# A change to a kernel

A Trainium2 kernel in Tile. Each change is traced through the code before it is run; then its result is given, and at the end why.

## The inputs

From the reference program:

~~~python
D_MODEL = 1024
BATCH = 1
SEQ = 1024
DEPTH = 1
MIX_WIDTH = D_MODEL
SB_HEADS = 8
SB_HEAD_DIM = 64
SB_WIDTH = SB_HEADS * SB_HEAD_DIM
SB_SCALE = SB_HEAD_DIM ** -0.5
MLA_HEADS = 4
QK_NOPE = 128
QK_ROPE = 64
V_DIM = 128
Q_LORA = 256
KV_LORA = 128
MLA_WIDTH = MLA_HEADS * V_DIM
MLA_SCALE = (QK_NOPE + QK_ROPE) ** -0.5
ROPE_BASE = 10000.0
IN_COLS = 3 * SB_WIDTH + Q_LORA + KV_LORA + QK_ROPE
D_FF = 4 * D_MODEL
BLOCK_Q = 128
NORM_EPS = 1e-6
_first_inputs = first_inputs
_narrow_inputs = first_inputs
MEM_LEN = 256
BRANCH_WIDTH = 512
N_BRANCHES = 5
GDN_HEADS = 4
GDN_HEAD_DIM = 128
GDN_CONV = 4
GDN_CHUNK = 64
CONF_WIDTH = 31
SWA_Q_HEADS = 8
SWA_KV_HEADS = 2
SWA_HEAD_DIM = 64
WINDOW = 128
REL_BUCKETS = 32
REL_MAX_DIST = 128
LRU_BLOCKS = 8
LRU_BLOCK_W = BRANCH_WIDTH // LRU_BLOCKS
LRU_CONV = 4
LRU_C = 8.0
XATTN_HEADS = 4
XATTN_HEAD_DIM = BRANCH_WIDTH // XATTN_HEADS
IN_COLS_2 = sum(SPLIT_SIZES)
_first_inputs_2 = second_inputs
def setup_inputs(seed=0):
    out = dict(first_inputs(seed))
    for name, value in second_inputs(seed + 1).items():
        if name != "x":
            out[name + "_2"] = value
    return out
def setup_inputs(seed=0):
    import zlib
    import numpy as np
    out = dict(_drawn_inputs(seed))
    spreads = {}
    factors = {'g_pre_2': 3.256,
     'g_post_2': 6.338,
     'b_in_2': 7.649,
     'a_log_2': 3.627,
     'a_dt_bias_2': 2.75,
     'a_norm_g_2': 26.596,
     'b_dw_b_2': 2.77,
     'b_ln_g_2': 29.917,
     'b_ln_b_2': 32.864,
     'c_sinks_2': 200.0,
     'rel_bias_2': 200.0,
     'd_conv_b_2': 62.376,
     'd_w_a_2': 64.0,
     'd_b_a_2': 64.0,
     'd_w_x_2': 64.0,
     'd_b_x_2': 42.896,
     'd_lambda_2': 56.408,
     'g_mem_2': 4.809,
     'd_conv_w_2': 8.0}
    for name, (base, spread) in spreads.items():
        noise = np.random.default_rng([zlib.crc32(name.encode()), seed]).standard_normal(out[name].shape)
        drawn = base * np.exp(spread * noise) if base else spread * noise
        out[name] = __import__('jax').numpy.asarray(drawn.astype(out[name].dtype))
    for name, factor in factors.items():
        out[name] = (out[name] * factor).astype(out[name].dtype)
    return out
~~~

## The kernel

This version passes the check below. Parts that the changes do not touch are left out, as marked.

~~~python
import itertools
import math
from contextlib import ExitStack
import numpy as np
import concourse.bass as bass
import concourse.tile as tile
from concourse import mybir
from concourse.masks import make_identity
from concourse._compat import with_exitstack
F32 = mybir.dt.float32
F32R = mybir.dt.float32r
I32 = mybir.dt.int32
AF = mybir.ActivationFunctionType
ALU = mybir.AluOpType
AX = mybir.AxisListType
PSUM = bass.MemoryType.PSUM
DRAM = bass.MemoryType.DRAM
P = 128
S = 1024
D = 1024
NT = S // P
EPS = 1e-6
NEG = -1.0e30
def f(ap):
    return ap.bitcast(F32)
class K:
    def __init__(self, ctx, tc, I):
        self.tc, self.nc, self.I, self.ctx = tc, tc.nc, I, ctx
        nc = self.nc
        pool = lambda name, bufs, **k: ctx.enter_context(tc.tile_pool(name=name, bufs=bufs, **k))
        self.cp = pool("cp", 1)
        self.a16 = pool("a16", 4)
        self.st = pool("st", 4)
        self.dram = pool("dram", 1, space=DRAM)
        self.n = 0
        self.ident = self.cp.tile([P, P], F32, name="ident")
        make_identity(nc, self.ident)
        self.zero1 = self.cp.tile([P, 1], F32, name="zero1")
        nc.gpsimd.memset(self.zero1, 0.0)
        self.mhalf = self.cp.tile([P, 8], F32, name="mhalf")
        nc.gpsimd.memset(self.mhalf, -0.5)
    def weights(self, es, raw, hi, lo):
        for name, bufs in (("wraw", raw), ("wh", hi), ("wl", lo)):
            setattr(self, name, es.enter_context(self.tc.tile_pool(name=self.nm(name), bufs=bufs, reuse_waits="tile")))
    def psum(self, es, nb, ns, nf=0):
        pool = lambda name, bufs: es.enter_context(self.tc.tile_pool(name=self.nm(name), bufs=bufs, space=PSUM,
                                                                     reuse_waits="tile"))
        self.ps_b = pool("ps_b", nb) if nb else None
        self.ps_s = pool("ps_s", ns)
        self.ps_f = pool("ps_f", nf) if nf else None
    def nm(self, base):
        self.n += 1
        return f"{base}_{self.n}"
    def big(self):
        return self.ps_b.tile([P, 1024], F32, tag="pb", name=self.nm("pb"))
    def small(self):
        return self.ps_s.tile([P, 512], F32, tag="ps", name=self.nm("ps"))
    def wide(self):
        return self.ps_f.tile([P, 512], F32, tag="pf", name=self.nm("pf"))
    def half16(self, dt=F32R):
        return self.a16.tile([P, 8, 512], dt, tag="a", name=self.nm("a"))
    def bcast(self, pool, src, n, name, **k):
        t = pool.tile([P, n], F32, name=name, **k)
        self.nc.scalar.dma_start(out=t, in_=src.to_broadcast([P, n]))
        return t
    def wsplit(self, src, kk, n):
        nc = self.nc
        raw = self.wraw.tile([P, 1024], F32, tag="raw", name=self.nm("raw"))
        hi = self.wh.tile([P, 1024], F32R, tag="hi", name=self.nm("whi"))
        lo = self.wl.tile([P, 1024], F32R, tag="lo", name=self.nm("wlo"))
        m = kk * n
        nc.sync.dma_start(out=raw[:, :m].rearrange("p (k n) -> p k n", k=kk), in_=src)
        nc.scalar.copy(hi[:, :m], raw[:, :m])
        nc.vector.tensor_sub(lo[:, :m], raw[:, :m], f(hi[:, :m]))
        v = lambda t: t[:, :m].rearrange("p (k n) -> p k n", k=kk)
        return v(hi), v(lo)
    def split(self, src, hi, lo):
        self.nc.scalar.copy(hi, src)
        self.nc.vector.tensor_sub(lo, src, f(hi))
    def mm3(self, out, lh, ll, rh, rl, start, stop):
        mm = self.nc.tensor.matmul
        mm(out, lhsT=lh, rhs=rh, start=start, stop=False)
        mm(out, lhsT=lh, rhs=rl, start=False, stop=False)
        mm(out, lhsT=ll, rhs=rh, start=False, stop=stop)
    def proj_t(self, src, kk, m, act):
        hi, lo = self.wsplit(src, kk, m)
        return self.proj_w(hi, lo, kk, m, act)
    def proj_w(self, hi, lo, kk, m, act):
        ps = self.big()
        for half in range(2):
            ah, al = act(half)
            for k in range(kk):
                self.mm3(ps[:m, half * 512:half * 512 + 512], hi[:, k, :], lo[:, k, :],
                         ah[:, k, :], al[:, k, :], k == 0, k == kk - 1)
        return ps
    def proj_halves(self, src, kk, m, act, done):
        hi, lo = self.wsplit(src, kk, m)
        for half in range(2):
            ps = self.small()
            ah, al = act(half)
            for k in range(kk):
                self.mm3(ps[:m], hi[:, k, :], lo[:, k, :], ah[:, k, :], al[:, k, :], k == 0, k == kk - 1)
            done(ps, slice(half * 512, half * 512 + 512))
    def rstd(self, ss, n, width):
        nc = self.nc
        r = self.st.tile([P, 8], F32, tag="rstd", name=self.nm("rstd"))
        nc.gpsimd.tensor_scalar(r[:, :width], ss, 1.0 / n, EPS, ALU.mult, ALU.add)
        nc.gpsimd.tensor_tensor(r[:, :width], r[:, :width], self.mhalf[:, :width], op=ALU.pow)
        return r[:, :width]
    def sumsq(self, src, acc, junk):
        self.nc.scalar.activation(junk, src, AF.Square, accum_out=acc)
    def row_rstd(self, src, junk, n=1024):
        ss = self.st.tile([P, 1], F32, tag="ss", name=self.nm("ss"))
        self.sumsq(src, ss, junk)
        return self.rstd(ss, n, 1)
    def to_t(self, src, t, halves, k0=0, nk=8):
        nc = self.nc
        hi, lo = halves[t // 4]
        c = (t % 4) * P
        for j in range(0, nk, 4):
            m = min(4, nk - j)
            pt = self.small()
            for i in range(m):
                nc.tensor.transpose(pt[:, i * P:(i + 1) * P], src[:, (j + i) * P:(j + i + 1) * P], self.ident)
            v = pt[:, :m * P].rearrange("p (k n) -> p k n", k=m)
            self.split(v, hi[:, k0 + j:k0 + j + m, c:c + P], lo[:, k0 + j:k0 + j + m, c:c + P])
def weave(main, fill, ratio):
    due = 0.0
    for _ in main:
        due += ratio
        while due >= 1.0:
            due -= 1.0
            if next(fill, True) is True:
                due = -1e9
def mix(*parts):
    gens, counts = list(parts[::2]), parts[1::2]
    order = sorted(((i + 0.5) / n, g) for g, n in enumerate(counts) for i in range(n))
    for _, g in order:
        if next(gens[g], True) is not True:
            yield
    for g in gens:
        yield from g
def drain(gen):
    for _ in gen:
        pass
def wt(w, c0, n, k0=0, kk=8):
    return w[k0 * P:(k0 + kk) * P, c0:c0 + n].rearrange("(k p) n -> p k n", p=P)
def col(v, n):
    return v.rearrange("(k p) -> p k", p=P)
def rope_tables(k, pool):
    nc, I = k.nc, k.I
    posi = pool.tile([P, NT], I32, name="posi")
    nc.scalar.dma_start(out=posi, in_=I["positions"].rearrange("o (t p) -> p (o t)", p=P))
    pos = pool.tile([P, NT], F32, name="pos")
    nc.vector.tensor_copy(pos, posi)
    inv = k.bcast(pool, I["inv_freq"], 32, "inv")
    cs = []
    for nm_, quarter in (("cos", 0.25), ("sin", 0.0)):
        ang = pool.tile([P, NT, 32], F32, name="ang" + nm_)
        nc.vector.tensor_tensor(ang, pos.unsqueeze(2).to_broadcast([P, NT, 32]),
                                inv.unsqueeze(1).to_broadcast([P, NT, 32]), op=ALU.mult)
        r = pool.tile([P, NT, 32], F32, name="rnd" + nm_)
        nc.vector.tensor_scalar(r, ang, 1.0 / (2 * math.pi), quarter, ALU.mult, ALU.add)
        nc.vector.tensor_scalar(r, r, 12582912.0, None, ALU.add)
        nc.vector.tensor_scalar(r, r, 12582912.0, None, ALU.subtract)
        for part in TWO_PI:
            nc.vector.scalar_tensor_tensor(ang, r, -part, ang, ALU.mult, ALU.add)
        nc.vector.tensor_scalar(ang, ang, quarter * 2 * math.pi, None, ALU.add)
        nc.vector.tensor_scalar(ang, ang, 3.1415925, -3.1415925, ALU.min, ALU.max)
        nc.scalar.activation(r, ang, AF.Sin)
        cs.append(r)
    return cs
TWO_PI = (6.28125, 0.0019350051879882812, 3.019916050561733e-07)
def rope(k, src, out1, out2, cos, sin, tmp):
    nc = k.nc
    x1, x2 = src
    a, b = tmp
    nc.vector.tensor_tensor(a, x1, cos, op=ALU.mult)
    nc.vector.tensor_tensor(b, x2, sin, op=ALU.mult)
    nc.vector.tensor_sub(out1, a, b)
    nc.vector.tensor_tensor(a, x2, cos, op=ALU.mult)
    nc.vector.tensor_tensor(b, x1, sin, op=ALU.mult)
    nc.vector.tensor_add(out2, a, b)
def key_range(nk):
    if nk == 640:
        return 128, (384, 256)
    if nk <= 512:
        return 0, (nk,)
    return 0, (512, nk - 512)
def pair_split(k, ps, a, b, w):
    nc = k.nc
    nc.scalar.copy(a[0:64, w], ps[0:64])
    nc.scalar.copy(b[64:128, w], ps[64:128])
    nc.vector.tensor_sub(a[64:128, w], ps[0:64], f(a[0:64, w]))
    nc.vector.tensor_sub(b[0:64, w], ps[64:128], f(b[64:128, w]))
def block_one(k, h):
    nc, tc, I = k.nc, k.tc, k.I
    with ExitStack() as es:
        pl = lambda name, bufs: es.enter_context(tc.tile_pool(name=name, bufs=bufs, reuse_waits="tile"))
        k.weights(es, 2, 3, 3)
        c1 = pl("b1c", 1)
        op = pl("op", 2)
        av = pl("av", 3)
        sb = es.enter_context(ExitStack())
        qk = sb.enter_context(tc.tile_pool(name="qk", bufs=12, reuse_waits="tile"))
        at = sb.enter_context(tc.tile_pool(name="at", bufs=8, reuse_waits="tile"))
        cos, sin = rope_tables(k, c1)
        negmask = c1.tile([P, P], F32, name="negmask")
        nc.gpsimd.memset(negmask, 0.0)
        nc.gpsimd.affine_select(negmask, negmask, pattern=[[-1, P]], compare_op=ALU.is_ge, fill=NEG,
                                base=0, channel_multiplier=1)
        gq = k.bcast(c1, I["q_a_norm_g"], 256, "gq")
        gkv = k.bcast(c1, I["kv_a_norm_g"], 128, "gkv")
        win = I["w_in"][0]
        att = lambda dt=F32: at.tile([P, 1024], dt, tag="at", name=k.nm("at"))
        gB = k.bcast(at, I["attn_norm_g"], 1024, "gBa", tag="at")
        u = [(k.half16(), k.half16()) for _ in range(2)]
        for t in range(NT):
            xt = att()
            nc.sync.dma_start(out=xt, in_=I["x"][0, t * P:(t + 1) * P, :])
            xs = att()
            r = k.row_rstd(xt, xs)
            nc.vector.scalar_tensor_tensor(xs, xt, r, gB, ALU.mult, ALU.mult)
            k.to_t(xs, t, u)
        uact = lambda half: u[half]
        oD = [k.dram.tile([P, 1024], F32, name=f"oD{j}") for j in range(8)]
        o_tile = lambda: op.tile([P, 1024], F32, tag="o", name=k.nm("o"))
        def q_tile(dt=F32R):
            return qk.tile([P, 1024], dt, tag="qk", name=k.nm("qk"))
        def v_pair(p):
            vt = q_tile(F32)
            k.proj_halves(wt(win, 1024 + 128 * p, 128), 8, 128, uact, lambda ps, w: nc.scalar.copy(vt[:, w], ps))
            vh, vl = q_tile(), q_tile()
            for g in range(2):
                pt = k.small()
                for i in range(4):
                    t = 4 * g + i
                    nc.tensor.transpose(pt[:, i * P:(i + 1) * P], vt[:, t * P:(t + 1) * P], k.ident)
                w = slice(g * 512, g * 512 + 512)
                k.split(pt, vh[:, w], vl[:, w])
            return tuple(x.rearrange("p (t n) -> p t n", t=NT) for x in (vh, vl))
        def qk_pair(p):
            qa, qb = q_tile(), q_tile()
            k.proj_halves(wt(win, 128 * p, 128), 8, 128, uact, lambda ps, w: pair_split(k, ps, qa, qb, w))
            ks = [(q_tile(), q_tile()) for _ in range(2)]
            def keys(ps, w):
                for i, (kh, kl) in enumerate(ks):
                    s, o = slice(64 * i, 64 * i + 64), slice(64 - 64 * i, 128 - 64 * i)
                    nc.scalar.copy(kh[s, w], ps[s])
                    nc.vector.tensor_sub(kl[s, w], ps[s], f(kh[s, w]))
                    nc.gpsimd.dma_start(out=kh[o, w], in_=kh[s, w])
                    nc.gpsimd.dma_start(out=kl[o, w], in_=kl[s, w])
            k.proj_halves(wt(win, 512 + 128 * p, 128), 8, 128, uact, keys)
            return (qa, *ks[0]), (qb, *ks[1])
        def scores(t, passes):
            nk = (t + 1) * P
            z = k.big()
            c0, parts = key_range(nk)
            a = 0
            for n in parts:
                for i, (l, r) in enumerate(passes):
                    nc.tensor.matmul(z[:, c0 + a:c0 + a + n], lhsT=l[:, t * P:(t + 1) * P], rhs=r[:, a:a + n],
                                     start=(i == 0), stop=(i == len(passes) - 1))
                a += n
            return z[:, c0:c0 + nk], nk
        def sb_head(hd, q, kh, kl, vh, vl, ot):
            vc = slice(64 * (hd % 2), 64 * (hd % 2) + 64)
            po = None
            for t in range(NT):
                z, nk = scores(t, ((q, kh), (q, kl)))
                keep, a = att(), att()
                nc.scalar.activation(keep[:, :nk], z, AF.Sigmoid, scale=-0.125)
                nc.scalar.activation(a[:, :nk], z, AF.Sigmoid, scale=0.125)
                dg = slice(nk - P, nk)
                for x, fill in ((keep, 1.0), (a, 0.0)):
                    nc.gpsimd.affine_select(x[:, dg], x[:, dg], pattern=[[-1, P]], compare_op=ALU.is_gt, fill=fill,
                                            base=0, channel_multiplier=1)
                nc.vector.tensor_tensor_scan(keep[:, 0:nk][:, ::-1], keep[:, 0:nk][:, ::-1],
                                             k.zero1.to_broadcast([P, nk]), 1.0, ALU.mult, ALU.add)
                nc.vector.tensor_tensor(a[:, :nk - 1], a[:, :nk - 1], keep[:, 1:nk], op=ALU.mult)
                if t % 4 == 0:
                    po = k.small()
                c = (t % 4) * P
                for k0 in range(0, t + 1, 4):
                    m = min(4, t + 1 - k0)
                    pt = k.small()
                    for i in range(m):
                        nc.tensor.transpose(pt[:, i * P:(i + 1) * P], a[:, (k0 + i) * P:(k0 + i + 1) * P], k.ident)
                    ah = av.tile([P, 512], F32R, tag="ah", name=k.nm("ah"))
                    al = av.tile([P, 512], F32R, tag="al", name=k.nm("al"))
                    k.split(pt[:, :m * P], ah[:, :m * P], al[:, :m * P])
                    for i in range(m):
                        kc = k0 + i
                        w = slice(i * P, (i + 1) * P)
                        k.mm3(po[:64, c:c + P], vh[:, kc, vc], vl[:, kc, vc], ah[:, w], al[:, w], kc == 0, kc == t)
                if t % 4 == 3:
                    b = 64 * (hd % 2)
                    nc.scalar.copy(ot[b:b + 64, (t // 4) * 512:(t // 4) * 512 + 512], po[:64])
        for p in range(4):
            heads = qk_pair(p)
            vh, vl = v_pair(p)
            ot = o_tile()
            for i, (q, kh, kl) in enumerate(heads):
                sb_head(2 * p + i, q, kh, kl, vh, vl, ot)
            nc.scalar.dma_start(out=oD[p], in_=ot)
        cD = k.dram.tile([NT, P, 448], F32, name="cD")
        for c0, n in ((0, 256), (256, 192)):
            ws = [k.wsplit(wt(win, 1536 + c0, n, k0, 4), 4, n) for k0 in (0, 4)]
            for t in range(NT):
                ps = k.small()
                ah, al = u[t // 4]
                c = (t % 4) * P
                for kk in range(8):
                    hi, lo = ws[kk // 4]
                    k.mm3(ps[:, :n], ah[:, kk, c:c + P], al[:, kk, c:c + P], hi[:, kk % 4, :], lo[:, kk % 4, :],
                          kk == 0, kk == 7)
                cs = av.tile([P, 256], F32, tag="cs", name=k.nm("cs"), bufs=2)
                nc.scalar.copy(cs[:, :n], ps[:, :n])
                nc.sync.dma_start(out=cD[t, :, c0:c0 + n], in_=cs[:, :n])
        sb.close()
        qk = pl("mq", 10)
        at = pl("mat", 8)
        mc = pl("mc", 1)
        kr = mc.tile([P, NT, 64], F32, name="kr")
        cT = (k.a16.tile([P, 3, 1024], F32R, tag="a", name="cTh"), k.a16.tile([P, 3, 1024], F32R, tag="a", name="cTl"))
        for t in range(NT):
            cn = mc.tile([P, 448], F32, tag="cn", name=k.nm("cn"), bufs=3)
            nc.sync.dma_start(out=cn, in_=cD[t])
            junk = mc.tile([P, 384], F32, tag="cj", name=k.nm("cj"), bufs=1)
            ssc = k.st.tile([P, 2], F32, tag="ssc", name=k.nm("ssc"))
# ... lines 331 to 338 left out
            for i in range(3):
                nc.tensor.transpose(pt[:, i * P:(i + 1) * P], cn[:, i * P:(i + 1) * P], k.ident)
            v = pt[:, :384].rearrange("p (k n) -> p k n", k=3)
            w = slice(t * P, (t + 1) * P)
            k.split(v, cT[0][:, :, w], cT[1][:, :, w])
        cq = lambda half: tuple(x[:, 0:2, half * 512:half * 512 + 512] for x in cT)
        ckv = lambda half: tuple(x[:, 2:3, half * 512:half * 512 + 512] for x in cT)
        krd = att()
        kr4 = krd.rearrange("p (t d e) -> p t d e", t=NT, d=2)
        tmp = att().rearrange("p (a t e) -> p a t e", a=4, t=NT)
        rope(k, (kr[:, :, 0:32], kr[:, :, 32:64]), kr4[:, :, 0, 0:32], kr4[:, :, 0, 32:64], cos, sin, (tmp[:, 0], tmp[:, 1]))
        nc.vector.tensor_copy(kr4[:, :, 1, :], kr4[:, :, 0, :])
        krh, krl = q_tile(), q_tile()
        for g in range(2):
            pt = k.small()
            for i in range(4):
                t = 4 * g + i
                nc.tensor.transpose(pt[:, i * P:(i + 1) * P], krd[:, t * P:(t + 1) * P], k.ident)
            w = slice(g * 512, g * 512 + 512)
            k.split(pt, krh[:, w], krl[:, w])
        wkv = I["w_kv_b"][0].rearrange("p (h n) -> p h n", h=4)
        wqb = I["w_q_b"][0].rearrange("(k p) (h n) -> p k h n", p=P, h=4)
        vm = (k.a16.tile([P, NT, 512], F32R, tag="a", name="vmh"), k.a16.tile([P, NT, 512], F32R, tag="a", name="vml"))
        wv = k.wsplit(wkv[:, :, 128:256], 4, 128)
        wvh, wvl = (x.rearrange("p k n -> p (k n)") for x in wv)
        for t in range(NT):
            ps = k.small()
            w = slice(t * P, (t + 1) * P)
            k.mm3(ps, cT[0][:, 2, w], cT[1][:, 2, w], wvh, wvl, True, True)
            k.split(ps, vm[0][:, t, :], vm[1][:, t, :])
        def q_rot(p):
            qn = att()
            w2 = []
            for kk in range(2):
                w2.append(k.wsplit(wqb[:, kk, 2 * p:2 * p + 2, 128:192], 2, 64))
            for t in range(NT):
                ps = k.small()
# ... lines 376 to 386 left out
            rope(k, (qv[:, :, :, 0:32], qv[:, :, :, 32:64]), qov[:, :, :, 0:32], qov[:, :, :, 32:64], cb, sb,
                 (tm[:, 0], tm[:, 1]))
            qa, qb = q_tile(), q_tile()
            for g in range(2):
                pt = k.small()
                for i in range(4):
                    t = 4 * g + i
                    nc.tensor.transpose(pt[:, i * P:(i + 1) * P], qo[:, t * P:(t + 1) * P], k.ident)
                pair_split(k, pt, qa, qb, slice(g * 512, g * 512 + 512))
            return qa, qb
        scale = 192 ** -0.5
        for hd in range(4):
            if hd % 2 == 0:
                qr = q_rot(hd // 2)
            ot = o_tile()
            wq = k.wsplit(wqb[:, :, hd, 0:128], 2, 128)
            ps = k.proj_w(wq[0], wq[1], 2, 128, cq)
            qh, ql = q_tile(), q_tile()
            k.split(ps, qh, ql)
            wk = k.wsplit(wkv[:, hd:hd + 1, 0:128], 1, 128)
            ps = k.proj_w(wk[0], wk[1], 1, 128, ckv)
            kh, kl = q_tile(), q_tile()
            k.split(ps, kh, kl)
            passes = ((qh, kh), (ql, kh), (qh, kl), (qr[hd % 2], krh), (qr[hd % 2], krl))
            for g in range(2):
                pb = []
                for t in range(4 * g, 4 * g + 4):
                    z, nk = scores(t, passes)
                    nc.vector.tensor_tensor(z[:, nk - P:nk], z[:, nk - P:nk], negmask, op=ALU.add)
                    mx = k.st.tile([P, 1], F32, tag="mx", name=k.nm("mx"))
# ... lines 417 to 419 left out
                    sm = k.st.tile([P, 1], F32, tag="sm", name=k.nm("sm"))
                    nc.scalar.activation(p_[:, :nk], z, AF.Exp, bias=mx, scale=scale, accum_out=sm)
                    nc.vector.reciprocal(sm, sm)
                    nc.vector.tensor_scalar(p_[:, :nk], p_[:, :nk], sm, None, ALU.mult)
                    pb.append(p_)
                po = k.small()
                for kc in range(4 * g + 4):
                    b0 = max(0, kc - 4 * g)
                    pt = k.small()
                    for b in range(b0, 4):
                        nc.tensor.transpose(pt[:, b * P:(b + 1) * P], pb[b][:, kc * P:(kc + 1) * P], k.ident)
                    ah = av.tile([P, 512], F32R, tag="ah", name=k.nm("ah"))
                    al = av.tile([P, 512], F32R, tag="al", name=k.nm("al"))
                    w = slice(b0 * P, 512)
                    k.split(pt[:, w], ah[:, w], al[:, w])
                    d = slice(hd * P, hd * P + P)
                    k.mm3(po[:, w], vm[0][:, kc, d], vm[1][:, kc, d], ah[:, w], al[:, w], kc == 0, kc == 4 * g + 3)
                nc.scalar.copy(ot[:, g * 512:g * 512 + 512], po)
            nc.scalar.dma_start(out=oD[4 + hd], in_=ot)
    hp_ = k.ctx.enter_context(tc.tile_pool(name="hres", bufs=8, reuse_waits="tile"))
    with ExitStack() as es:
        pl = lambda name, bufs: es.enter_context(tc.tile_pool(name=name, bufs=bufs, reuse_waits="tile"))
        c2 = pl("b1o", 1)
        xp = pl("xp", 8)
        k.weights(es, 2, 4, 4)
        att = lambda: c2.tile([P, 1024], F32, tag="junk", name=k.nm("junk"), bufs=2)
        gcol = c2.tile([P, 8], F32, name="gcol")
        nc.scalar.dma_start(out=gcol[:, 0:4], in_=col(I["sb_out_norm_g"][0], 4))
        nc.scalar.dma_start(out=gcol[:, 4:8], in_=col(I["mla_out_norm_g"][0], 4))
        oT = []
        for j in range(8):
            oT.append(xp.tile([P, 1024], F32, tag="ot", name=f"oT{j}"))
            nc.sync.dma_start(out=oT[j], in_=oD[j])
        sso = k.st.tile([P, 2, 8], F32, tag="sso", name="sso", bufs=1)
        for br in range(2):
            for t in range(NT):
                pt = k.small()
                for i in range(4):
                    nc.tensor.transpose(pt[:, i * P:(i + 1) * P], oT[4 * br + i][:, t * P:(t + 1) * P], k.ident)
                junk = att()
                k.sumsq(pt, sso[:, br, t:t + 1], junk[:, :512])
# ... lines 461 to 469 left out
        for t in range(NT):
            h.append(hp_.tile([P, 1024], F32, tag="h", name=k.nm("h")))
            nc.sync.dma_start(out=h[t], in_=I["x"][0, t * P:(t + 1) * P, :])
        wo = I["w_o"][0]
        for cg in range(4):
            ws = [k.wsplit(wt(wo, cg * 256, 256, k0, 4), 4, 256) for k0 in (0, 4)]
            cw = slice(cg * 256, cg * 256 + 256)
            for t in range(NT):
                ps = k.small()
                ah, al = mixed[t // 4]
                c = (t % 4) * P
                for br in range(2):
                    hi, lo = ws[br]
                    for kk in range(4):
                        k.mm3(ps[:, br * 256:br * 256 + 256], ah[:, 4 * br + kk, c:c + P], al[:, 4 * br + kk, c:c + P],
                              hi[:, kk, :], lo[:, kk, :], kk == 0, kk == 3)
                for br in range(2):
                    nc.vector.scalar_tensor_tensor(h[t][:, cw], ps[:, br * 256:br * 256 + 256], ro[br][:, t:t + 1],
                                                   h[t][:, cw], ALU.mult, ALU.add)
    with ExitStack() as es:
        pl = lambda name, bufs: es.enter_context(tc.tile_pool(name=name, bufs=bufs, reuse_waits="tile"))
        mp = pl("mp", 2)
        hp = pl("hp", 8)
        k.weights(es, 2, 5, 5)
        gB = k.bcast(mp, I["mlp_norm_g"], 1024, "gBm", bufs=1)
        v = [(k.half16(), k.half16()) for _ in range(2)]
        norm_to_t(k, mp, h, gB, v)
        vact = lambda half: v[half]
        wu, wd = I["w_up"][0], I["w_down"][0]
        for g in range(8):
            hh, hl = [], []
            for c in range(4):
                ps = k.proj_t(wt(wu, g * 512 + c * P, P), 8, P, vact)
                r = mp.tile([P, 1024], F32, tag="relu", name=k.nm("relu"))
                nc.scalar.activation(r, ps, AF.Relu)
                nc.vector.tensor_tensor(r, r, r, op=ALU.mult)
                for x in (hh, hl):
                    x.append(hp.tile([P, 1024], F32R, tag="hid", name=k.nm("hid")))
                k.split(r, hh[c], hl[c])
            ws = [k.wsplit(wt(wd, 0, 1024, g * 4 + c, 1), 1, 1024) for c in range(4)]
            for t in range(NT):
                ps = k.big()
                tw = slice(t * P, (t + 1) * P)
                for c in range(4):
                    hi, lo = ws[c]
                    for half in range(2):
                        w = slice(half * 512, half * 512 + 512)
                        k.mm3(ps[:, w], hh[c][:, tw], hl[c][:, tw], hi[:, 0, w], lo[:, 0, w], c == 0, c == 3)
                nc.vector.tensor_add(h[t], h[t], ps)
def norm_to_t(k, pool, h, gB, halves):
    nc = k.nc
    for t in range(NT):
        xs = pool.tile([P, 1024], F32, tag="xs", name=k.nm("xs"))
        r = k.row_rstd(h[t], xs)
        nc.vector.scalar_tensor_tensor(xs, h[t], r, gB, ALU.mult, ALU.mult)
        k.to_t(xs, t, halves)
BR_A, BR_B, BR_C, BR_D, BR_E = range(5)
def t5_onehot():
    n = np.arange(128)
    large = 16 + (np.log(np.maximum(n, 1) / 16) / np.log(128 / 16) * 16).astype(np.int32)
    b = np.where(n < 16, n, np.minimum(large, 31))
    return (np.arange(32)[:, None] == b[::-1][None, :]).astype(np.float32)
PS = (1, 3, 3)
RA, RB, RC, RD, RE, RF, RG = 0.4, 2.5, 1.0, 1.5, 2.0, 2.0, 1.0
class Two:
    def __init__(self, k, ctx, hid, dbg):
        self.k, self.nc, self.tc, self.I, self.dbg = k, k.nc, k.tc, k.I, dbg
        self.hid, self.ctx = hid, ctx
        pool = lambda name, bufs: ctx.enter_context(k.tc.tile_pool(name=name, bufs=bufs, reuse_waits="tile"))
        k.weights(ctx, 2, 2, 2)
        self.c = pool("b2c", 1)
        self.yp = pool("b2y", 8)
        self.gp = pool("b2g", 4)
        self.xp = pool("b2x", 2)
        self.oD = k.dram.tile([5, 4, P, 1024], F32, name="oD2")
        self.mD = [k.dram.tile([P, 1024], F32, name=f"mD{d}") for d in range(8)]
        self.win = self.I["w_in_2"][0]
    def units(self, es, n):
        self.u = es.enter_context(self.tc.tile_pool(name=self.k.nm("b2u"), bufs=n, reuse_waits="tile"))
    def unit(self, dt=F32, name="u"):
        return self.u.tile([P, 1024], dt, tag="u", name=self.k.nm(name))
    def gt(self, name):
        return self.gp.tile([P, 1024], F32, tag="g", name=self.k.nm(name))
    def hact(self, half):
        return self.hid[half]
    def rows_to_cols(self, srcs, name):
# ... lines 556 to 562 left out
        ps = k.small()
        nc.tensor.transpose(ps[:, :n], rows[:n, :P], k.ident[:n, :n])
        t = self.c.tile([P, n], F32, name=name)
        nc.vector.tensor_copy(t, ps[:, :n])
        return t
    def setup(self):
        I = self.I
# ... lines 570 to 583 left out
    def col0(self, i):
        return 128 * i if i < 16 else 2056 + 128 * (i - 16)
    def proj(self, i):
        k = self.k
        hi, lo = k.wsplit(wt(self.win, self.col0(i), P), 8, P)
        for half in range(2):
            ps = k.wide()
            ah, al = self.hact(half)
            for kk in range(8):
                k.mm3(ps, hi[:, kk, :], lo[:, kk, :], ah[:, kk, :], al[:, kk, :], kk == 0, kk == 7)
            yield ps, self.bias[:, i:i + 1], slice(half * 512, half * 512 + 512)
    def put(self, n, j, o):
        self.nc.sync.dma_start(out=self.oD[n, j], in_=o)
    def finish(self, n, z0, ys, js=range(4)):
        k, nc = self.k, self.nc
        for j in js:
# ... lines 600 to 609 left out
            hi, lo = (self.yp.tile([P, 1024], F32R, tag="y", name=k.nm("y")) for _ in range(2))
# ... lines 611 to 631 left out
    def conv_in(self, i, pad):
        x = self.xp.tile([P, 1056], F32, tag="xin", name=self.k.nm("xin"))[:, :pad + 1024]
        self.nc.gpsimd.memset(x[:, 0:pad], 0.0)
        for ps, b, w in self.proj(i):
            self.nc.scalar.activation(x[:, pad + w.start:pad + w.stop], ps, AF.Identity, bias=b)
        return x
    def conv(self, out, x, w, taps, b=None):
        nc = self.nc
        if b is None:
            nc.vector.tensor_scalar(out, x[:, 0:1024], w(0), None, ALU.mult)
        else:
            nc.vector.tensor_scalar(out, x[:, 0:1024], w(0), b, ALU.mult, ALU.add)
        for t in range(1, taps):
            nc.vector.scalar_tensor_tensor(out, x[:, t:t + 1024], w(t), out, ALU.mult, ALU.add)
            if t % 4 == 0:
                yield
    def log1p(self, out, e, tmp):
        nc = self.nc
        u, l, m = tmp
        nc.vector.tensor_scalar(u, e, 1.0, None, ALU.add)
        nc.scalar.activation(l, u, AF.Ln)
        nc.vector.tensor_scalar(u, u, -1.0, None, ALU.add)
        nc.vector.tensor_scalar(m, u, 0.0, None, ALU.is_equal)
        nc.vector.tensor_add(u, u, m)
        nc.vector.reciprocal(u, u)
        nc.vector.tensor_tensor(l, l, u, op=ALU.mult)
        nc.vector.tensor_add(l, l, m)
        nc.vector.tensor_tensor(out, l, e, op=ALU.mult)
    def softplus(self, out, z, tmp):
        nc = self.nc
        e, u, l, m = tmp
        nc.scalar.activation(e, z, AF.Abs)
        nc.scalar.activation(e, e, AF.Exp, scale=-1.0)
        self.log1p(e, e, (u, l, m))
        nc.vector.scalar_tensor_tensor(out, z, 0.0, e, ALU.max, ALU.add)
    def delta_gates(self):
        k, nc, I = self.k, self.nc, self.I
        c = self.c
        raw = k.wraw.tile([P, 1024], F32, tag="raw", name="rawg")
        hi = k.wh.tile([P, 1024], F32R, tag="hi", name="whig")
        lo = k.wl.tile([P, 1024], F32R, tag="lo", name="wlog")
# ... lines 673 to 679 left out
        gb = c.tile([36, 2], F32, name="gb")
# ... lines 681 to 692 left out
        N = lambda nm: c.tile([P, NT, 4], F32, name="gd_" + nm)
        pt = k.small()
# ... lines 695 to 699 left out
        al, g = N("al"), N("g")
# ... lines 701 to 705 left out
        tri = c.tile([P, P], F32, name="tri")
# ... lines 707 to 709 left out
        gt = c.tile([P, 4, NT], F32, name="gd_gt")
        nc.vector.tensor_copy(gt.rearrange("p h t -> p t h"), g)
        nc.tensor.matmul(pg[:, :32], lhsT=tri, rhs=gt.rearrange("p h t -> p (h t)"), start=True, stop=True)
        self.G = c.tile([P, 4, NT], F32, name="gd_G")
        nc.vector.tensor_copy(self.G.rearrange("p h t -> p (h t)"), pg[:, :32])
        pt = k.small()
# ... lines 716 to 718 left out
        self.gd = k.dram.tile([32, P], F32, name="gd")
        nc.sync.dma_start(out=self.gd, in_=gr[:32, :P])
        self.eG = c.tile([P, 4, NT], F32, name="gd_eG")
        nc.scalar.activation(self.eG, self.G, AF.Exp)
        self.blk = k.dram.tile([32, 4, 32, 32], F32, name="blkA")
        self.blx = k.dram.tile([32, 4, 32, 32], F32, name="blkX")
        self.m5 = c.tile([P, P], F32, name="m5")
        self.m6 = c.tile([P, P], F32, name="m6")
# ... lines 727 to 731 left out
    def delta_head(self, h, T):
# ... lines 733 to 747 left out
        N = lambda nm: self.st.tile([P, NT], F32, tag="n" + nm, name=k.nm("n" + nm))
        ss = self.st.tile([P, 2, NT], F32, tag="nss", name=k.nm("nss"))
# ... lines 750 to 763 left out
        rr = self.st.tile([P, 2, NT], F32, tag="nrr", name=k.nm("nrr"))
# ... lines 765 to 787 left out
        L, LT = self.unit(name="L"), self.unit(name="LT")
# ... lines 789 to 838 left out
    def delta_inverse(self, h, T):
        k, nc = self.k, self.nc
        X, XT = self.unit(name="X"), self.unit(name="XT")
# ... lines 842 to 852 left out
        B, V = self.unit(name="B"), self.unit(name="V")
# ... lines 854 to 881 left out
        kb = self.unit(name="kb")
# ... lines 883 to 897 left out
    def delta_scan(self, hs, Ts):
# ... lines 899 to 906 left out
        for t in range(NT):
            tw = slice(t * P, (t + 1) * P)
            for h in hs:
                T = Ts[h]
                S = state[h]
                po = k.small()
                vn = self.sm.tile([P, P], F32, tag="vn", name=k.nm("vn"))
# ... lines 914 to 918 left out
                if t < NT - 1:
                    pn = k.small()
                    nc.tensor.matmul(pn[:, 0:P], lhsT=T["k3"][:, t], rhs=vn, start=True, stop=True)
                    S2 = self.sm.tile([P, P], F32, tag=f"S{h % 2}", name=k.nm("S"))
# ... lines 923 to 930 left out
                nc.tensor.matmul(pq[:, 0:P], lhsT=T["at"][:, t], rhs=vn, start=S is None, stop=True)
                nc.scalar.activation(o[h][:, tw], pq[:, 0:P], AF.Copy, scale=T["rq"][:, t:t + 1])
            yield
        for h in hs:
            junk = self.unit(name="junk")
            ss = self.st.tile([P, NT], F32, tag="nso", name=k.nm("nso"))
# ... lines 937 to 947 left out
    def delta_setup(self, es):
        k, nc = self.k, self.nc
        pool = lambda name, bufs: es.enter_context(self.tc.tile_pool(name=name, bufs=bufs, reuse_waits="tile"))
        self.st = pool("gst", 2)
        self.sm = pool("gsm", 2)
        self.atD = [k.dram.tile([P, 1024], F32, name=f"atD{h}") for h in range(4)]
        self.qdD = [k.dram.tile([P, 1024], F32, name=f"qdD{h}") for h in range(4)]
        self.mh2 = self.c.tile([P, 2, NT], F32, name="mh2")
        nc.gpsimd.memset(self.mh2, -0.5)
    def glu_b(self, j, xs):
        k, nc = self.k, self.nc
        sg = self.unit(name="sgb")
        for ps, b, w in self.proj(20 + j):
            nc.scalar.activation(sg[:, w], ps, AF.Sigmoid, bias=b)
            yield
        x = self.xp.tile([P, 1056], F32, tag="xin", name=self.k.nm("xin"))[:, :1054]
        nc.gpsimd.memset(x[:, 0:30], 0.0)
        for ps, b, w in self.proj(16 + j):
            nc.vector.scalar_tensor_tensor(x[:, 30 + w.start:30 + w.stop], ps, b, sg[:, w], ALU.add, ALU.mult)
            yield
        xs.append((x, sg))
    def conv_b(self, j, xs, cs):
        x, sg = xs[j]
        yield from self.conv(sg, x, lambda t: self.bw[:, t, j:j + 1], 31, self.bdb[:, j:j + 1])
        cs.append(sg)
    def norm_b(self, cs):
        k, nc = self.k, self.nc
        st = self.cst
        for half in range(2):
            xn = []
            for t in range(4 * half, 4 * half + 4):
# ... lines 979 to 981 left out
                bn = st.tile([P, 6], F32, tag="bn", name=k.nm("bn"))
                mv = st.tile([P, 2], F32, tag="mv", name=k.nm("mv"))
# ... lines 984 to 1004 left out
    def softmax4(self, z, scale, src, st, sink=None):
        k, nc = self.k, self.nc
        mx = st.tile([P, 4], F32, tag="mx4", name=k.nm("mx4"))
        sm = st.tile([P, 4], F32, tag="sm4", name=k.nm("sm4"))
# ... lines 1009 to 1015 left out
        if sink is not None:
            es = st.tile([P, 4], F32, tag="es4", name=k.nm("es4"))
# ... lines 1018 to 1021 left out
    def prob_t(self, z, part, b0=0):
        k, nc = self.k, self.nc
        pt = k.small()
        for t in range(b0, 4):
            nc.tensor.transpose(pt[:, t * P:(t + 1) * P], z[:, t, part * P:(part + 1) * P], k.ident)
        hl = self.unit(F32R, "ahl")
        w = slice(b0 * P, 512)
        w2 = slice(512 + b0 * P, 1024)
        k.split(pt[:, w], hl[:, w], hl[:, w2])
        return hl[:, 0:512], hl[:, 512:1024]
    def bias_split(self, ps, b, hi, lo):
        nc = self.nc
        nc.scalar.activation(hi, ps, AF.Identity, bias=b)
        nc.vector.scalar_tensor_tensor(lo, ps, b, f(hi), ALU.add, ALU.subtract)
    def swa_bias(self):
        k, nc, I = self.k, self.nc, self.I
        oh = self.unit(name="oh")
        rb = self.c.tile([32, 8], F32, name="rb")
        nc.scalar.dma_start(out=oh[:32, :P], in_=I["onehot"])
        nc.scalar.dma_start(out=rb, in_=I["rel_bias_2"])
        ps = k.small()
# ... lines 1043 to 1046 left out
        fd = k.dram.tile([8, 384], F32, name="fd")
        nc.sync.dma_start(out=fd, in_=fl[:8, :384])
        self.skew = k.dram.tile([8, P, 384], F32, name="skew")
# ... lines 1050 to 1064 left out
        keys = [(self.unit(F32R, "kh"), self.unit(F32R, "kl")) for _ in range(2)]
        rows = [(slice(64 * i, 64 * i + 64), slice(64 - 64 * i, 128 - 64 * i)) for i in range(2)]
        for ps, b, w in self.proj(32):
            for (s, o), (kh, kl) in zip(rows, keys):
                self.bias_split(ps[s], b[s], kh[s, w], kl[s, w])
        for (s, o), (kh, kl) in zip(rows, keys):
            nc.gpsimd.dma_start(out=kh[o], in_=kh[s])
            nc.gpsimd.dma_start(out=kl[o], in_=kl[s])
        vt = self.unit(name="vt")
        for ps, b, w in self.proj(33):
            nc.scalar.activation(vt[:, w], ps, AF.Identity, bias=b)
        vh, vl = self.unit(F32R, "vh"), self.unit(F32R, "vl")
# ... lines 1077 to 1129 left out
    def branch_d(self):
        k, nc, I = self.k, self.nc, self.I
        c = self.c
        small = lambda nm: c.tile([P, 4], F32, name="d_" + nm)
# ... lines 1134 to 1238 left out
    def run(self, x1d, out):
# ... lines 1240 to 1259 left out
        fill = itertools.chain(fill, self.finish(BR_B, 24, yb), self.merge(BR_B, yb))
        with ExitStack() as es:
            self.units(es, 13)
            weave(self.branch_c(), fill, RE)
            fill = itertools.chain(fill, self.finish(BR_C, 34, yc), self.merge(BR_C, yc))
            weave(self.branch_d(), fill, RF)
        fill = itertools.chain(fill, self.finish(BR_D, 42, yd), self.merge(BR_D, yd))
        with ExitStack() as es:
            self.units(es, 13)
            self.delta_setup(es)
            for h0 in (0, 2):
                Ts = {h: {} for h in (h0, h0 + 1)}
                for h in Ts:
                    weave(self.delta_head(h, Ts[h]), fill, RA)
                weave(self.delta_blocks(h0), fill, RB)
                for h in Ts:
                    weave(self.delta_inverse(h, Ts[h]), fill, RC)
                    self.delta_uw(Ts[h])
                weave(self.delta_scan(list(Ts), Ts), fill, RD)
        drain(fill)
        drain(self.finish(BR_A, 12, ya))
        drain(self.merge(BR_A, ya))
        self.units(self.ctx, 13)
        merged = []
        for d in range(8):
            merged.append(self.unit(name="merged"))
            nc.sync.dma_start(out=merged[d], in_=self.mD[d])
        ms = [(k.half16(), k.half16()) for _ in range(2)]
        for half in range(2):
            w = slice(half * 512, half * 512 + 512)
            for d in range(8):
                k.split(merged[d][:, w], ms[half][0][:, d, :], ms[half][1][:, d, :])
        gB = k.bcast(self.u, I["g_post_2"], 1024, k.nm("gpost"), tag="u")
        ys = [self.yp.tile([P, 1024], F32, tag="y", name=k.nm("yo")) for _ in range(NT)]
        wo = I["w_out_2"][0]
        for cg in range(4):
            ws = [k.wsplit(wt(wo, cg * 256, 256, k0, 4), 4, 256) for k0 in (0, 4)]
            for t in range(NT):
                ps = k.small()
                ah, al = ms[t // 4]
                c = (t % 4) * P
                for kk in range(8):
                    hi, lo = ws[kk // 4]
                    k.mm3(ps[:, :256], ah[:, kk, c:c + P], al[:, kk, c:c + P], hi[:, kk % 4, :], lo[:, kk % 4, :], kk == 0, kk == 7)
                nc.scalar.copy(ys[t][:, cg * 256:cg * 256 + 256], ps[:, :256])
        for t in range(NT):
            x1 = self.unit(name="x1")
            nc.sync.dma_start(out=x1, in_=x1d[t])
            xs = self.unit(name="xo")
            r = k.row_rstd(ys[t], xs)
            nc.vector.scalar_tensor_tensor(xs, ys[t], r, gB, ALU.mult, ALU.mult)
            nc.vector.tensor_add(xs, xs, x1)
            nc.sync.dma_start(out=out[0, t * P:(t + 1) * P, :], in_=xs)
@with_exitstack
def body(ctx, tc, I, out, dbg=None):
    k = K(ctx, tc, I)
    nc = tc.nc
    hstack = ExitStack()
    k.ctx = hstack
    h = []
    k.psum(hstack, 2, 4)
    block_one(k, h)
    x1d = [k.dram.tile([P, 1024], F32, name=f"x1d{t}") for t in range(NT)]
    hid = [(k.half16(), k.half16()) for _ in range(2)]
    with tc.tile_pool(name="fin", bufs=2, reuse_waits="tile") as fp:
        gF = k.bcast(fp, I["final_norm_g"].unsqueeze(0), 1024, "gF", bufs=1)
        gP = k.bcast(fp, I["g_pre_2"], 1024, "gP", bufs=1)
        for t in range(NT):
            x1 = fp.tile([P, 1024], F32, tag="x1", name=k.nm("x1"))
            r = k.row_rstd(h[t], x1)
            nc.vector.scalar_tensor_tensor(x1, h[t], r, gF, ALU.mult, ALU.mult)
            nc.scalar.dma_start(out=x1d[t], in_=x1)
            xs = fp.tile([P, 1024], F32, tag="xs", name=k.nm("xs"))
            r = k.row_rstd(x1, xs)
            nc.vector.scalar_tensor_tensor(xs, x1, r, gP, ALU.mult, ALU.mult)
            k.to_t(xs, t, hid)
    hstack.close()
    with ExitStack() as es:
        Two(k, es, hid, dbg).run(x1d, out)
INV_FREQ = (10000.0 ** (-np.arange(32, dtype=np.float64) / 32)).astype(np.float32).reshape(1, 32)
_INS = ['x', 'positions', 'attn_norm_g', 'w_in', 'q_a_norm_g', 'w_q_b', 'kv_a_norm_g', 'w_kv_b', 'sb_out_norm_g',
# ... lines 1341 to 1344 left out
_OUTS = [((1, 1024, 1024), 'float32')]
def kernel(**inputs):
    import concourse.bacc as _bacc
    from concourse.bass_utils import run_bass_kernel_spmd as _run
    nc = _bacc.Bacc("TRN2", target_bir_lowering=False, num_devices=1)
    arrays, args = {}, {}
    named = [(n, np.ascontiguousarray(inputs[n])) for n in _INS] + [("inv_freq", INV_FREQ), ("onehot", t5_onehot())]
    for name, a in named:
        arrays[f"in_{name}_dram"] = a
        args[name] = nc.dram_tensor(f"in_{name}_dram", a.shape, mybir.dt.from_np(a.dtype), kind="ExternalInput").ap()
    outs = [nc.dram_tensor(f"out_{i}_dram", shape, mybir.dt.from_np(np.dtype(dtype)), kind="ExternalOutput").ap()
            for i, (shape, dtype) in enumerate(_OUTS)]
    with tile.TileContext(nc, schedule_with_timeline_sim=True) as tc:
        body(tc, args, outs[0])
    r = _run(nc, [arrays], core_ids=[0])
    return r.results[0]["out_0_dram"]
~~~

## The check

Each version is built for the chip and then run in the instruction-level simulator with its race detector on. The run must end, and the outputs must be finite and agree with the reference within bounds. A version can fail by a data race, a semaphore race, a deadlock, NaN or inf, wrong values, a read of memory that it has not written, or a refusal by the build. The simulator fills memory that was never written with NaN and refuses most reads of bytes that still belong to an earlier tile. Tile gives a tile its slot at its first write; tiles of one tag take their slots in the order in which the code first writes them, while other ready work may be reordered; a deadlock over slots is found when the kernel is built.

## Change 1, to the kernel above

~~~diff
--- before.py
+++ after.py
@@ -56,7 +56,7 @@
     def small(self):
         return self.ps_s.tile([P, 512], F32, tag="ps", name=self.nm("ps"))
     def wide(self):
-        return self.ps_f.tile([P, 512], F32, tag="pf", name=self.nm("pf"))
+        return self.ps_f.tile([P, 512], F32, tag="pf", name=self.nm("pf")) if self.ps_f else self.small()
     def half16(self, dt=F32R):
         return self.a16.tile([P, 8, 512], dt, tag="a", name=self.nm("a"))
     def bcast(self, pool, src, n, name, **k):
@@ -96,11 +96,12 @@
     def proj_halves(self, src, kk, m, act, done):
         hi, lo = self.wsplit(src, kk, m)
         for half in range(2):
-            ps = self.small()
+            ps = self.wide()
             ah, al = act(half)
             for k in range(kk):
                 self.mm3(ps[:m], hi[:, k, :], lo[:, k, :], ah[:, k, :], al[:, k, :], k == 0, k == kk - 1)
             done(ps, slice(half * 512, half * 512 + 512))
+            yield
     def rstd(self, ss, n, width):
         nc = self.nc
         r = self.st.tile([P, 8], F32, tag="rstd", name=self.nm("rstd"))
@@ -193,16 +194,19 @@
     nc.scalar.copy(b[64:128, w], ps[64:128])
     nc.vector.tensor_sub(a[64:128, w], ps[0:64], f(a[0:64, w]))
     nc.vector.tensor_sub(b[0:64, w], ps[64:128], f(b[64:128, w]))
+PSB = (2, 2, 2)
+RS = 0.4
 def block_one(k, h):
     nc, tc, I = k.nc, k.tc, k.I
     with ExitStack() as es:
         pl = lambda name, bufs: es.enter_context(tc.tile_pool(name=name, bufs=bufs, reuse_waits="tile"))
-        k.weights(es, 2, 3, 3)
         c1 = pl("b1c", 1)
-        op = pl("op", 2)
+        op = pl("op", 1)
         av = pl("av", 3)
         sb = es.enter_context(ExitStack())
-        qk = sb.enter_context(tc.tile_pool(name="qk", bufs=12, reuse_waits="tile"))
+        k.psum(sb, *PSB)
+        k.weights(sb, 2, 2, 2)
+        qk = sb.enter_context(tc.tile_pool(name="qk", bufs=16, reuse_waits="tile"))
         at = sb.enter_context(tc.tile_pool(name="at", bufs=8, reuse_waits="tile"))
         cos, sin = rope_tables(k, c1)
         negmask = c1.tile([P, P], F32, name="negmask")
@@ -227,21 +231,9 @@
         o_tile = lambda: op.tile([P, 1024], F32, tag="o", name=k.nm("o"))
         def q_tile(dt=F32R):
             return qk.tile([P, 1024], dt, tag="qk", name=k.nm("qk"))
-        def v_pair(p):
-            vt = q_tile(F32)
-            k.proj_halves(wt(win, 1024 + 128 * p, 128), 8, 128, uact, lambda ps, w: nc.scalar.copy(vt[:, w], ps))
-            vh, vl = q_tile(), q_tile()
-            for g in range(2):
-                pt = k.small()
-                for i in range(4):
-                    t = 4 * g + i
-                    nc.tensor.transpose(pt[:, i * P:(i + 1) * P], vt[:, t * P:(t + 1) * P], k.ident)
-                w = slice(g * 512, g * 512 + 512)
-                k.split(pt, vh[:, w], vl[:, w])
-            return tuple(x.rearrange("p (t n) -> p t n", t=NT) for x in (vh, vl))
-        def qk_pair(p):
+        def pair(p, out):
             qa, qb = q_tile(), q_tile()
-            k.proj_halves(wt(win, 128 * p, 128), 8, 128, uact, lambda ps, w: pair_split(k, ps, qa, qb, w))
+            yield from k.proj_halves(wt(win, 128 * p, 128), 8, 128, uact, lambda ps, w: pair_split(k, ps, qa, qb, w))
             ks = [(q_tile(), q_tile()) for _ in range(2)]
             def keys(ps, w):
                 for i, (kh, kl) in enumerate(ks):
@@ -250,8 +242,18 @@
                     nc.vector.tensor_sub(kl[s, w], ps[s], f(kh[s, w]))
                     nc.gpsimd.dma_start(out=kh[o, w], in_=kh[s, w])
                     nc.gpsimd.dma_start(out=kl[o, w], in_=kl[s, w])
-            k.proj_halves(wt(win, 512 + 128 * p, 128), 8, 128, uact, keys)
-            return (qa, *ks[0]), (qb, *ks[1])
+            yield from k.proj_halves(wt(win, 512 + 128 * p, 128), 8, 128, uact, keys)
+            vh, vl = q_tile(), q_tile()
+            def values(ps, w):
+                vt = av.tile([P, 512], F32, tag="vt", name=k.nm("vt"), bufs=1)
+                nc.scalar.copy(vt, ps)
+                pt = k.small()
+                for i in range(4):
+                    nc.tensor.transpose(pt[:, i * P:(i + 1) * P], vt[:, i * P:(i + 1) * P], k.ident)
+                k.split(pt, vh[:, w], vl[:, w])
+            yield from k.proj_halves(wt(win, 1024 + 128 * p, 128), 8, 128, uact, values)
+            t3 = lambda x: x.rearrange("p (t n) -> p t n", t=NT)
+            out.append(((qa, *ks[0]), (qb, *ks[1]), t3(vh), t3(vl)))
         def scores(t, passes):
             nk = (t + 1) * P
             z = k.big()
@@ -296,28 +298,36 @@
                 if t % 4 == 3:
                     b = 64 * (hd % 2)
                     nc.scalar.copy(ot[b:b + 64, (t // 4) * 512:(t // 4) * 512 + 512], po[:64])
+                yield
+        cD = k.dram.tile([NT, P, 448], F32, name="cD")
+        def latents():
+            for c0, n in ((0, 256), (256, 192)):
+                ws = [k.wsplit(wt(win, 1536 + c0, n, k0, 4), 4, n) for k0 in (0, 4)]
+                for t in range(NT):
+                    ps = k.wide()
+                    ah, al = u[t // 4]
+                    c = (t % 4) * P
+                    for kk in range(8):
+                        hi, lo = ws[kk // 4]
+                        k.mm3(ps[:, :n], ah[:, kk, c:c + P], al[:, kk, c:c + P], hi[:, kk % 4, :], lo[:, kk % 4, :],
+                              kk == 0, kk == 7)
+                    cs = av.tile([P, 256], F32, tag="cs", name=k.nm("cs"), bufs=2)
+                    nc.scalar.copy(cs[:, :n], ps[:, :n])
+                    nc.sync.dma_start(out=cD[t, :, c0:c0 + n], in_=cs[:, :n])
+                    yield
+        pairs = []
+        drain(pair(0, pairs))
         for p in range(4):
-            heads = qk_pair(p)
-            vh, vl = v_pair(p)
+            *heads, vh, vl = pairs[p]
             ot = o_tile()
+            fill = pair(p + 1, pairs) if p < 3 else latents()
             for i, (q, kh, kl) in enumerate(heads):
-                sb_head(2 * p + i, q, kh, kl, vh, vl, ot)
+                weave(sb_head(2 * p + i, q, kh, kl, vh, vl, ot), fill, RS if p < 3 else 1.0)
             nc.scalar.dma_start(out=oD[p], in_=ot)
-        cD = k.dram.tile([NT, P, 448], F32, name="cD")
-        for c0, n in ((0, 256), (256, 192)):
-            ws = [k.wsplit(wt(win, 1536 + c0, n, k0, 4), 4, n) for k0 in (0, 4)]
-            for t in range(NT):
-                ps = k.small()
-                ah, al = u[t // 4]
-                c = (t % 4) * P
-                for kk in range(8):
-                    hi, lo = ws[kk // 4]
-                    k.mm3(ps[:, :n], ah[:, kk, c:c + P], al[:, kk, c:c + P], hi[:, kk % 4, :], lo[:, kk % 4, :],
-                          kk == 0, kk == 7)
-                cs = av.tile([P, 256], F32, tag="cs", name=k.nm("cs"), bufs=2)
-                nc.scalar.copy(cs[:, :n], ps[:, :n])
-                nc.sync.dma_start(out=cD[t, :, c0:c0 + n], in_=cs[:, :n])
+            drain(fill)
         sb.close()
+        k.psum(es, 2, 4)
+        k.weights(es, 2, 3, 3)
         qk = pl("mq", 10)
         at = pl("mat", 8)
         mc = pl("mc", 1)
@@ -441,6 +451,7 @@
         pl = lambda name, bufs: es.enter_context(tc.tile_pool(name=name, bufs=bufs, reuse_waits="tile"))
         c2 = pl("b1o", 1)
         xp = pl("xp", 8)
+        k.psum(es, 2, 4)
         k.weights(es, 2, 4, 4)
         att = lambda: c2.tile([P, 1024], F32, tag="junk", name=k.nm("junk"), bufs=2)
         gcol = c2.tile([P, 8], F32, name="gcol")
@@ -490,6 +501,7 @@
         pl = lambda name, bufs: es.enter_context(tc.tile_pool(name=name, bufs=bufs, reuse_waits="tile"))
         mp = pl("mp", 2)
         hp = pl("hp", 8)
+        k.psum(es, 2, 4)
         k.weights(es, 2, 5, 5)
         gB = k.bcast(mp, I["mlp_norm_g"], 1024, "gBm", bufs=1)
         v = [(k.half16(), k.half16()) for _ in range(2)]
@@ -1317,11 +1329,12 @@
     hstack = ExitStack()
     k.ctx = hstack
     h = []
-    k.psum(hstack, 2, 4)
     block_one(k, h)
     x1d = [k.dram.tile([P, 1024], F32, name=f"x1d{t}") for t in range(NT)]
     hid = [(k.half16(), k.half16()) for _ in range(2)]
-    with tc.tile_pool(name="fin", bufs=2, reuse_waits="tile") as fp:
+    with ExitStack() as es:
+        fp = es.enter_context(tc.tile_pool(name="fin", bufs=2, reuse_waits="tile"))
+        k.psum(es, 2, 4)
         gF = k.bcast(fp, I["final_norm_g"].unsqueeze(0), 1024, "gF", bufs=1)
         gP = k.bcast(fp, I["g_pre_2"], 1024, "gP", bufs=1)
         for t in range(NT):
~~~

### Trace

1. Hunks, in order.
 - `wide()` falls back to `small()` when `ps_f` is None.
 - `proj_halves` takes `wide()` and becomes a generator.
 - `PSB = (2, 2, 2)` and `RS` are new. In `block_one`, `op` goes 2 to 1. PSUM pools and `weights(sb, 2, 2, 2)` move into `sb`, and `qk` goes 12 to 16.
 - `v_pair` and `qk_pair` merge into the generator `pair`, with a new tag `vt` of [P, 512] F32, bufs 1, in `av`.
 - `sb_head` yields after each t. The latent projection becomes `latents()`, and `weave` mixes the fill in.
 - After `sb.close()` come `k.psum(es, 2, 4)` and `k.weights(es, 2, 3, 3)`.
 - The mixing, MLP and final-norm scopes open their own PSUM pools. `body` no longer opens them in `hstack`.

2. Do the PSUM banks fit? A `pb` tile is 1024 × 4 = 4096 bytes, two banks, and two of them take 4. `ps` with 2 and `pf` with 2 bring the total to 8. The later `(2, 4)` is 4 + 4 = 8, opened only after `sb.close()`. The Trainium skill (PSUM page) gives 8 banks of 2 KiB per partition, so each phase fits exactly.

3. Can two `ps` slots starve `sb_head`? At t=0 the first writes are pt (transposes), then po (`mm3`). At t=1, 2, 3 each pt is released by `k.split` while po holds the other slot. At t=3 po is copied to `ot` and ends. At t=4 the k0=0 pt takes one slot and the new po the other; the k0=4 pt then takes the slot freed by the first split. At t=7 the trips are k0=0 and k0=4, again one pt at a time. A fill step in `values` adds a pt at a yield, when at most po is live. Peak live count is 2 of 2, so program order never needs a third slot.

4. Other tags in program order. `pf` has one live tile per projection half and 2 slots. In `latents`, two `wsplit` results hold both `hi` and both `lo` slots until t=7; the second (c0=256) pair is written after those uses. `sb_head` takes no weight tile. `vt` ends with its four transposes before the next half. `ot` with one slot is written at t=3, sent to `oD[p]` after both heads, and only then is the next one written. No tag is over its count.

5. Who holds the `qk` slots? `pair` makes qa, qb, four key tiles, vh and vl, which is 8. While pair 0 is read, pair 1 is made: 16 of 16. Pair 2 starts after both heads of pair 0 are traced. The count closes at 16.

6. Does each pair exist before it is unpacked? `drain(pair(0, pairs))` runs all six yields and the append. For p=0, each `weave` over 8 yields at 0.4 gives about 3 steps, so about 6 for two heads. The append follows the sixth yield and is reached by `drain(fill)`. For p=3, 16 steps cover the 16 yields of `latents`, and the drain ends it. `pairs[1]` to `pairs[3]` are filled in time. `*heads, vh, vl` yields two triples and two value views.

7. Are the value columns right? The old code transposed `vt[:, t*P...]` for t=4g..4g+3 into columns g*512 onward. The new one holds one half in `vt` and writes `vh[:, w]` with w the same 512 columns, so tile t still lands at t*128. `uact` is unchanged. The closure over `ks` and `vh` is local to each generator, so interleaving cannot swap names.

8. New operands: `nc.scalar.copy(vt, ps)` reads PSUM and writes SBUF; the transposes read SBUF and write PSUM; `k.split` reads one PSUM tensor per instruction. The gpsimd DMAs touch SBUF only. Every engine is allowed its memory.

9. Does SBUF still fit in the `sb` phase? Bytes per partition, all pools open together:
 - `a16`: 4 × 8 × 512 × 4 = 65536
 - `qk`: 16 × 4096 = 65536
 - `at`: 8 × 4096 = 32768
 - weights: (2 + 2 + 2) × 4096 = 24576
 - `op`: 4096
 - `av`: ah 6144, al 6144, vt 2048, cs 2048 = 16384
 
 These sum to 208896.

10. `b1c` adds angcos, rndcos, angsin, rndsin at 8 × 32 × 4 = 1024 each (4096), negmask 512, gq 1024, gkv 512, inv 128, posi 32 and pos 32: 6336. The total is 215232. `cp` adds ident 512, mhalf 32 and zero1 (4, padded to 32): 576, giving 215808. `st` adds at least rstd 4 × 32 and ss 4 × 4.

11. The limit: the SBUF page of the Trainium skill gives 224 KiB active less 16 KiB of DMA-descriptor scratch, about 208 KiB = 212992 bytes. 215808 is over it by 2816 even without `st`.

12. Does the same sum admit the passing version? There `op` is 8192, `av` 14336, weights 32768, `qk` 49152, and `at`, `a16`, `b1c`, `cp` as above: 8192 + 14336 + 32768 + 49152 + 32768 + 65536 + 6336 + 576 = 209664. It fits with about 3.3 KB left. The change adds 16384 + 2048 and gives back 8192 + 4096, a net 6144, more than what was left.

13. Could a pool be counted twice or freed early? `sb` closes only after the p loop, and its `qk`, `at` and weights are all used together inside it. `b1c`, `op` and `av` live in `es` around it. `a16` is the constructor's. The four rope tiles have distinct names in a bufs=1 pool, and the first `r` stays live in `cs` while the second is made, so those cannot share. Even counting only the long-lived part of `b1c` (two tables 2048, negmask 512, gq 1024, gkv 512 = 4096) plus `cp` gives 208896 + 4096 + 576 = 213568, still above 212992.

14. The latent/MLA phase: `mq` 40960, `mat` 32768, weights 32768, `op` 4096, `av` 16384, `a16` 65536, `b1c` 6336, `cp` 576, and kr 2048, cn 5376, cj 1536 give 208384 from the printed tiles. That is below the limit, with lines left out. The remaining scopes keep their SBUF pools, and each opens PSUM before its first `small()`.

15. Weighing: control flow, slot counts, PSUM banks and value columns all close. The SBUF total in the first attention phase does not, and it would be met at pool allocation on every schedule, before anything runs. The remaining doubt is the word "about" on the 208 KiB figure. The forecast is that the build refuses for lack of SBUF space.

Verdict before the run: the build refuses it (chance of passing: 17 in 100).

### Result

The version was refused by the build.

~~~text
ValueError: Not enough space for pool "at" with 32 kb per partition, max_allocated=0 in MemoryType.SB. There was 27.78125 kb per partition left
  Pool allocated at kernel.py:210
  line 1371, in kernel: body(tc, args, outs[0])
~~~

## Trying a fix

Steps 9 to 11 found this: pool "at", 8 × 4096 bytes, is the 32 kb request, and 27.78125 kb is what the pools opened before it leave. A repair has to free 4.21875 kb; `sb_head` writes only `keep` and `a` per tile, so "at" can shrink.

~~~diff
--- before.py
+++ after.py
@@ -208,5 +208,5 @@
         k.weights(sb, 2, 2, 2)
         qk = sb.enter_context(tc.tile_pool(name="qk", bufs=16, reuse_waits="tile"))
-        at = sb.enter_context(tc.tile_pool(name="at", bufs=8, reuse_waits="tile"))
+        at = sb.enter_context(tc.tile_pool(name="at", bufs=6, reuse_waits="tile"))
         cos, sin = rope_tables(k, c1)
         negmask = c1.tile([P, P], F32, name="negmask")
~~~

With 6 buffers "at" asks for 24 kb of the 27.78125 left. Its live tiles are at most `gBa`, `xt` and `xs` in the norm loop, then `keep` and `a`, so six slots cannot starve. The interleaving and the 16 `qk` slots stay. The MLA phase holds 2048 bytes less than in the passing version. What remains is a hidden fault in the two-slot `ps` ring or the woven order, which steps 3 to 7 make unlikely. Chance of passing: 88 in 100.

The patched version passed the check.

The run confirms that the shortage is gone and that the check meets no second fault behind it; the patched version was not run on a chip. The patch cures the fault for the check, since "at" now asks for 24576 bytes of the 28448 left. It gives up two slots: `keep` and `a` of three tiles fit at once, no longer four. The weaving stays. Fewer `qk` slots were another place to mend, not tried here.

## Why change 1 failed

The rule that decides is that a pool must fit in the space that the pools still open leave, whatever it holds later; it comes from the message. The skill's figure of about 208 KiB gives the scale.

Before the change the same lines were protected only by a small remainder. The sum of step 12 leaves 3328 bytes, but the message, read against a limit of 212992 bytes, shows 1504 more bytes in use than the printed tiles account for, `st` among them, so on that reading 1824 were free. The change's net growth was more than three times that.

On a chip. The build refuses this version, so no program exists and nothing reaches a chip.

The trace in hindsight. The forecast was right, and by the true cause. Steps 9 to 12 decided it, with the passing version summed the same way as a control. Step 12's "fits with about 3.3 KB left" omits `st`, so it overstates the room. Step 10 counts "ss 4 × 4" unpadded although it pads `zero1` to 32; padded, it is 128, which leaves its "at least" standing. The result settles the doubt in step 15 over the word "about". Step 14 rested partly on left-out lines and said so.

Step 5's count of 16 is the full overlap of two pairs, an upper bound. At `RS = 0.4` the next pair's `vh` and `vl` are first written in the second head, when the first head's `qa` and two key tiles are no longer read, so 13 are live at most. The patched version keeps all 16 slots and takes the bytes from "at".

To carry over. When a change gives an SBUF pool more slots, a new tag or larger tiles, add up in bytes every SBUF pool open at that point, small padded pools included, and set the net growth against the room that the passing version had left.
